# A change to a kernel

A Trainium2 kernel in raw Bass. Each change is traced through the code before it is run; then its result is given, and at the end why.

## The inputs

From the reference program:

~~~python
D_MODEL = 1024
BATCH = 1
SEQ = 256
DEPTH = 1
N_HEADS = 8
HEAD_DIM = 64
ATTN_WIDTH = N_HEADS * HEAD_DIM
ROPE_THETA = 10000.0
MOBA_BLOCK = 256
MOBA_TOPK = 3
Q_CHUNK = 64
SSM_GROUP_SIZE = 16
SSM_GROUPS = 32
SSM_WIDTH = SSM_GROUPS * SSM_GROUP_SIZE
SSM_STATE = 64
DT_MIN = 0.001
DT_MAX = 0.1
IN_WIDTH = SSM_WIDTH + 3 * ATTN_WIDTH + 2 * D_MODEL
N_EXPERTS = 32
TOP_K = 4
D_FF = D_MODEL
SWIGLU_ALPHA = 1.702
SWIGLU_LIMIT = 7.0
MOE_BLOCK = 128
NORM_EPS = 1e-6
NEG_INF = -1e30
DEPTH_2 = 4
N_MIXERS = 3
N_CONV_LAYERS = (DEPTH_2 + 2) // 3
N_POOL_LAYERS = (DEPTH_2 + 1) // 3
N_ATTN_LAYERS = DEPTH_2 // 3
CONV_WIDTH = 3
POOL_WINDOWS = (2, 4, 8, 16)
N_POOL_GROUPS = len(POOL_WINDOWS)
POOL_GROUP_CH = D_MODEL // N_POOL_GROUPS
HEAD_DIM_2 = 128
N_HEADS_2 = D_MODEL // (2 * HEAD_DIM_2)
Q_BLOCK = 128
NUM_BUCKETS = 32
MAX_DISTANCE = 128
D_FF_2 = ((8 * D_MODEL // 3 + 255) // 256) * 256
EPS = 1e-6
_drawn_inputs = setup_inputs
def setup_inputs(seed=0):
    out = dict(first_inputs(seed))
    for name, value in second_inputs(seed + 1).items():
        if name != "x":
            out[name + "_2"] = value
    return out
def setup_inputs(seed=0):
    import zlib
    import numpy as np
    out = dict(_drawn_inputs(seed))
    spreads = {}
    factors = {'ssm_lam_re': 8.0, 'b_gate': 8.0, 'b_up': 8.0, 'b_down': 8.0, 'lambda_k1_2': 8.0}
    for name, (base, spread) in spreads.items():
        noise = np.random.default_rng([zlib.crc32(name.encode()), seed]).standard_normal(out[name].shape)
        drawn = base * np.exp(spread * noise) if base else spread * noise
        out[name] = jnp.asarray(drawn.astype(out[name].dtype))
    for name, factor in factors.items():
        out[name] = (out[name] * factor).astype(out[name].dtype)
    return out
~~~

## The kernel

This version passes the check below. Parts that the changes do not touch are left out, as marked.

~~~python
from contextlib import ExitStack
import numpy as np
import concourse.bass as bass
from concourse import mybir
ALU = mybir.AluOpType
ACT = mybir.ActivationFunctionType
AX_X = mybir.AxisListType.X
F32 = mybir.dt.float32
F32R = mybir.dt.float32r
I32 = mybir.dt.int32
P = 128
T = 256
# ... lines 13 to 20 left out
E, TOPK, F = 32, 4, 1024
CAP = 64
HALF = 512
EXTRA = T * TOPK // CAP
BLOCKS = E + EXTRA + 1
# ... lines 26 to 33 left out
HEADS2, HD2 = 4, 128
# ... lines 35 to 39 left out
PIECE = 16 * P
SLOTS = 12
PRE_SLOTS = 8
RAW = 6
AHEAD = 4
EARLY = 1
EXPERT_PIECES = 12
# ... lines 47 to 49 left out
ARENA = 17300
# ... lines 51 to 53 left out
class Columns:
    def __init__(self):
        self.n, self.at = 0, {}
    def add(self, name, width):
        self.at[name] = (self.n, width)
        self.n += width
PAR = Columns()
for _name, _w in (("c", KC), ("ada_b", 6 * KC), ("norm_g", 4 * KC), ("lam_re", ST), ("lam_im", ST), ("log_dt", ST),
                  ("b_re", SC * P), ("b_im", SC * P), ("c_re", ST * 32), ("c_im", ST * 32), ("ssm_d", SC),
                  ("router_w", KC * E), ("router_b", E),
                  ("norm_g2", LAYERS * 4 * KC), ("conv_w", 2 * 3 * KC), ("pool_scale", KC), ("lambdas", 4),
                  ("subln", 2), ("rel_bias", HEADS2)):
    PAR.add(_name, _w)
CON = Columns()
for _name, _w in (("ident", P), ("ones", P), ("before", P), ("rotate", P), ("causal", P), ("flip", P),
                  ("inv_freq", 1), ("eps", 1), ("slot", CAP), ("block", BLOCKS),
# ... lines 70 to 86 left out
def constants():
    out = np.zeros((P, CON.n), np.float32)
    def put(name, value):
        at, w = CON.at[name]
        out[: value.shape[0], at:at + w] = value
# ... lines 92 to 105 left out
    put("eps", np.full((P, 1), EPS))
    put("slot", np.tile(np.arange(CAP), (P, 1)))
    put("block", np.tile(np.arange(BLOCKS), (P, 1)))
# ... lines 109 to 115 left out
        self.engine, self.sem, self.n, self.before = engine, sem, 0, 0
# ... lines 117 to 120 left out
ADA_FIRST = 4
ADA_GROUPS = 6 * D // 512
ADA_HEADS = 8
assert ADA_GROUPS == ADA_FIRST + ADA_HEADS
def order_ahead_of_experts():
    ada = [("w_ada", t) for t in range(2 * ADA_GROUPS)]
    order = ada[:2 * ADA_FIRST] + [("w_in", t) for t in range(8)]
    for n in range(HEADS):
        order.append(("w_in", 8 + n))
        if n < ADA_HEADS:
            order += ada[2 * (ADA_FIRST + n):2 * (ADA_FIRST + n) + 2]
    order += [("w_attn", 0), ("w_glu", 0), ("w_attn", 1), ("w_ssm", 0), ("w_ssm", 1)] + [("w_out", t) for t in range(4)]
    return order
PRE = order_ahead_of_experts()
FRONT_SPLITS = ("y_a", 0, 1, 2, "y_s", 3, 4, "h0", 5, "h1", 6)
N_PRE = len(PRE)
GATES_AT = 2 * ADA_FIRST + 8
ATTN_AT = GATES_AT + HEADS + 2 * ADA_HEADS
# ... lines 139 to 144 stand in the diff
FFN_HEAD, FFN_BODY, FFN_TRIPS, FFN_TAIL = 5, 6, (FC2 - 3) // 2, 4
LAYER_AT = [sum(MIXER_PIECES[:i]) + i * FFN_PIECES for i in range(LAYERS)]
N_LATE = sum(MIXER_PIECES) + LAYERS * FFN_PIECES
assert EXPERT_PIECES == SLOTS and FFN_BODY == RAW and EXPERT_PIECES == 2 * RAW and FFN_HEAD + FFN_BODY * FFN_TRIPS == FFN_PIECES - FFN_TAIL
MIXER_H, FFN_H = (0, 0, 3, 5), (1, 2, 4, 6)
REGIONS = ((0, 0), (0, 1), (1, 0), (1, 1))
BY_HALF = ((0, 0), (1, 0), (0, 1), (1, 1))
RESULTS = 2 * LAYERS + 1
def result_signals():
    table, n = [[("out_done", i + 1) for i in range(4)]], 4
    for layer in range(LAYERS):
        first, end = LAYER_AT[layer], LAYER_AT[layer] + MIXER_PIECES[layer]
        if layer == POOL_LAYER:
            table.append([("out_done", n + i + 1) for i in range(3)] + [("late_pieces_read", end)])
            n += 3
        else:
            table.append([("out_done", n + 1), ("late_pieces_read", end - 2), ("out_done", n + 2), ("late_pieces_read", end)])
# ... lines 162 to 170 left out
GAIN_ROW = [k + (k > POOL_RESULT) for k in range(RESULTS)]
GAIN_ROW[POOL_RESULT] += 1
POOL_ROW = POOL_RESULT
def gain_block(row):
    if row == 0:
        return 4 * LAYERS + 1
    if row == POOL_ROW:
        return 4 * LAYERS
    k = GAIN_ROW.index(row)
    return 4 * ((k - 1) // 2) + (1 if k % 2 else 3)
def late_fills(n):
    return n // RAW + 1
def build(nc, io):
    with ExitStack() as ctx:
        sems = {}
        def sem(name):
            if name not in sems:
                sems[name] = ctx.enter_context(nc.semaphore(name))
            return sems[name]
        def sb(name, shape, dt=F32):
            return ctx.enter_context(nc.sbuf_tensor(name, shape, dt))
        with nc.sbuf_tensor("ring", [P, SLOTS, PIECE], F32) as ring:
            pass
        ring_parts = sb("ring_parts", [P, SLOTS, PIECE], F32R)
        with nc.sbuf_tensor("x", [P, KC, T], F32) as x:
            pass
        x_parts = sb("x_parts", [P, KC * T], F32R)
# ... lines 198 to 218 stand in the diff
        subln = sb("subln", [P, 2])
        with nc.sbuf_tensor("arena", [P, ARENA], F32) as arena:
            pass
        arena_parts = sb("arena_parts", [P, ARENA], F32R)
        stats = sb("stats", [P, 16])
        line_dram = nc.dram_tensor("line_scratch", [HEADS2, 2 * T], F32, kind="Internal")
        gain_dram = nc.dram_tensor("gain_scratch", [(4 * LAYERS + 2) * KC, P], F32, kind="Internal")
        def shaped(v, dims):
            if len(dims) == 2:
                return v.rearrange("p (a b) -> p a b", b=dims[1])
            if len(dims) == 3:
                return v.rearrange("p (a b c) -> p a b c", b=dims[1], c=dims[2])
            return v
        def view(at, *dims):
            return shaped(arena[:, at:at + int(np.prod(dims))], dims)
        def parts(at, *dims):
            return shaped(arena_parts[:, at:at + int(np.prod(dims))], dims)
        def pa(name, *dims):
            at, w = PAR.at[name]
            return shaped(par[:, at:at + w], dims)
# ... lines 239 to 241 left out
        def across(v, n):
            return v.unsqueeze(2).broadcast_to([v.shape[0], v.shape[1], n])
        def along(v, n):
            return v.unsqueeze(1).broadcast_to([v.shape[0], n, v.shape[1]])
        mixed = view(0, KC, T)
        squares = view(2048, KC, T)
        ident, ones = co("ident"), co("ones")
        s_wre, s_wim, s_tmp, s_re = (view(n * 1024, 4, T) for n in range(4))
        s_im = view(16272, 4, T)
        u_s, q_a, k_a = view(4096, SC, T), view(5120, SC, T), view(6144, SC, T)
        v_a = view(7168, TT, HEADS * HD)
        y_s, y_a = view(8192, SC, T), view(9216, SC, T)
        gates = view(10240, 2 * KC, T)
        probs, probs_t = view(14336, 3 * P), view(14720, 3 * P)
        cos_t, sin_t, rope_t, rope_k = (view(15104 + n * T, T) for n in range(4))
        smx, sng, ssum, srec = (view(16128 + 2 * n, TT) for n in range(4))
        (ssm_dt, ssm_th, ssm_k, ssm_sa, ssm_ca, ssm_sin, ssm_cos, ssm_ar, ssm_r, lb_re, lb_im, f_re, f_im, ssm_den, ssm_a,
         ssm_b, pw_re, pw_im, pw_a, pw_b) = (view(10240 + n * ST, ST) for n in range(20))
        ssm_rad = view(16144, ST)
        ph_re = ring[:, 8:10, :].rearrange("p a (b t) -> p (a b) t", t=T)
        ph_im = ring[:, 10:12, :].rearrange("p a (b t) -> p (a b) t", t=T)
# ... lines 263 to 269 stand in the diff
        g_tok = view(12800, HALF)
        hg = view(8704, 4, 2, CAP)
        act_t = view(9216, 4, 2, CAP)
        sel_t = view(9728, T)
        wts_t = view(12288, T)
        act_e, e_s, e_u, e_g = (view(13312 + n * HALF, HALF) for n in range(4))
        sel = view(15360, TT, CAP)
        picked_r = parts(15488, P)
        sel_w = view(15616, TT, P)
        posm = view(16256, TT, E)
        wts = view(16320, TT, E)
        lg = view(16384, TT, E)
        msk = view(16448, TT, E)
        eqm = view(16512, TT, E)
        cum = view(16576, TT, E)
        top = view(16640, TT, 8)
        nv1, need, wsum_t, wrec = (view(16656 + 2 * n, TT) for n in range(4))
        cnt, extra, start, end_, exc = (view(16664 + n * E, E) for n in range(5))
        owner = view(16824, BLOCKS)
        ahead = view(16824 + BLOCKS, BLOCKS)
        ended = view(13312, BLOCKS, E)
        ada_parts = (ada_sum[:], diagonal[:].rearrange("p a i -> p (a i)"))
        spare = diagonal[:].rearrange("p a i -> p (a i)").rearrange("p (m t) -> p m t", t=T)
# ... lines 293 to 297 left out
        spread_t = lnv[:].rearrange("p (t i) -> p t i", i=P)
# ... lines 299 to 308 left out
        o_tok = view(12288, 2, TT, 2 * HD2)
        hank = view(14336, HEADS2, 384)
        p2 = (view(15872, 2, T), spare)
        p2a = view(16384, T)
        p2b = view(16640, T)
        p2t = (view(16896, TT, P), view(13312, TT, P))
        mx2, ng2, sm2 = (view(17152 + 4 * n, 2, 2) for n in range(3))
        rc2 = view(17164, 2)
        o_sum, o_ln, o_rstd = (view(17166 + 2 * n, TT) for n in range(3))
        f_g, f_s, f_u = (view(6144 + 512 * n, 2, T) for n in range(3))
        f_a = view(7680, 2, T)
        f_parts = tuple(parts(8192 + 1024 * n, 2, 2, T) for n in range(2))
        psum = ctx.enter_context(nc.psum_tensor("psum", [P, 8, 512], F32))
        def halves(b, n=1):
            return psum[:, b:b + n, :].rearrange("p a (m t) -> p (a m) t", t=T)
        y_a_parts = (parts(4096, SC, T), parts(5120, SC, T))
        y_s_parts = (parts(3072, SC, T), parts(8192, SC, T))
        h_parts = ((parts(12288, 4, T), parts(13312, 4, T)), (parts(10240, 4, T), parts(11264, 4, T)))
# ... lines 327 to 334 stand in the diff
        def low_part(engine, n):
            s = n % RAW
            return engine.tensor_tensor(ring_parts[:, s, :], ring[:, s, :], ring_parts[:, RAW + s, :], ALU.subtract)
        late = sem("late_pieces_read")
        def wide(half):
            return slice(HALF * half, HALF * half + HALF)
        def tok(t):
            return slice(P * t, P * t + P)
        def place_of(c):
            return 4 * (c // 4) + 2 * (c % 2) + (c % 4) // 2
        def side(half):
            return slice(CAP * half, CAP * half + CAP)
        def row(name, index):
            return io[name][bass.ds(index, 1), :, :].rearrange("a p n -> (a p) n")
        block = ctx.enter_context(nc.Block())
        @block.sync
        def _(sp):
            sp.dma_start(par[:], io["par"][:]).then_inc(sem("par_in"), 16)
            for n, (name, t) in enumerate(PRE):
                if n >= PRE_SLOTS:
                    sp.wait_ge(pieces, n + 1 - PRE_SLOTS)
                sp.dma_start(ring[:, n % PRE_SLOTS, :], io[name][t]).then_inc(full[n % PRE_SLOTS], 16)
                if n == 0:
                    sp.dma_start(x[:], io["x"][:]).then_inc(sem("x_in"), 16)
                    sp.dma_start(con[:], io["con"][:]).then_inc(sem("con_in"), 16)
                    sp.dma_start(pos_i[:], io["pos"][:]).then_inc(sem("pos_in"), 16)
            sp.wait_ge(sem("phases_read"), 1)
            last_use = [(i, i % PRE_SLOTS) for i in range(N_PRE - PRE_SLOTS, N_PRE)]
            last_use += [(ATTN_AT + 2 + i, PRE_SLOTS + i % 4) for i in (3, 4, 5, 6)]
# ... lines 364 to 379 stand in the diff
                sp.dma_start(ring[:, n % RAW, :], io[name][t]).then_inc(late_full[n % RAW], 16)
            for layer in range(LAYERS):
                n = LAYER_AT[layer]
                for t in range(MIXER_PIECES[layer]):
                    load_late(n + t, f"w_mix{layer}", t)
                n, t0 = n + MIXER_PIECES[layer], layer * FFN_PIECES
                for t in range(FFN_HEAD + FFN_BODY):
                    load_late(n + t, "w_ffn", t0 + t)
                with sp.Fori(1, FFN_TRIPS) as i:
                    for t in range(FFN_HEAD, FFN_HEAD + FFN_BODY):
                        sp.wait_ge(late, i * FFN_BODY + (n + t + 1 - RAW))
                        sp.dma_start(ring[:, (n + t) % RAW, :], row("w_ffn", i * FFN_BODY + (t0 + t))
                                     ).then_inc(late_full[(n + t) % RAW], 16)
                for t in range(FFN_PIECES - FFN_TAIL, FFN_PIECES):
                    load_late(n + t, "w_ffn", t0 + t)
            for i, (t, half) in enumerate(REGIONS):
                sp.wait_ge(sem("out_ready"), i + 1)
                cols = slice(4 * half, 4 * half + 4)
                sp.dma_start(io["out"][:, cols, tok(t)], x[:, cols, tok(t)]).then_inc(sem("out_written"), 16)
            sp.wait_ge(sem("out_written"), 4 * 16)
        @block.tensor
        def _(pe):
# ... lines 402 to 404 left out
            def blocks_of(slot):
                return ring[:, slot, :].rearrange("p (b c) -> p b c", c=P)
# ... lines 407 to 410 left out
            def slot_parts(n):
                return ring_parts[:, RAW + n % RAW, :], ring_parts[:, n % RAW, :]
            def norm_sums(b, chunks=range(KC)):
# ... lines 414 to 418 left out
                if c == KC - 1:
                    last.then_inc(sem("norm_sums"), 1)
                    at["norm"] += 1
            def next_slot():
                slot = at["piece"] % PRE_SLOTS
                pe.wait_ge(full[slot], 16 * (at["piece"] // PRE_SLOTS + 1))
# ... lines 425 to 427 left out
            norm_sums(6)
            pe.wait_ge(sem("lam2_ready"), 1)
            mm(psum[0:HEADS2, 5, 0:2 * T - 1], pa("rel_bias")[0:BUCKETS, :], co("bucket")[0:BUCKETS, :],
# ... lines 431 to 433 left out
            def conditioning(bank):
                for half in range(2):
                    slot = next_slot()
                    for k in range(4):
                        last = mm(psum[32 * k:32 * k + 32, bank, :], cond[:, 4 * half + k:4 * half + k + 1].broadcast_to([P, 32]),
                                  ring[:, slot, k * 512:(k + 1) * 512], start=half == 0, stop=half == 1,
                                  skip_group_check=True, tile_position=(0, 32 * k))
                    last.then_inc(pieces, 1)
# ... lines 442 to 451 left out
            def pair(src, ready=None):
# ... lines 453 to 464 left out
                last.then_inc(pieces, 1)
                at["pair"] += 1
            def ssm_in(part):
# ... lines 468 to 472 left out
                for m, w in enumerate((pa("b_re", SC, P), pa("b_im", SC, P))):
# ... lines 474 to 506 left out
            for half in range(2):
                slot = next_slot()
                for k in range(4 * half, 4 * half + 4):
                    for t in range(TT):
                        last = mm(psum[:, t, :], h[:, k, t * P:(t + 1) * P], ring[:, slot, (k % 4) * 512:(k % 4 + 1) * 512],
                                  start=k == 0, stop=k == KC - 1)
                last.then_inc(pieces, 1)
# ... lines 514 to 542 left out
            def gates_of(head):
# ... lines 544 to 549 left out
                last.then_inc(pieces, 1)
# ... lines 551 to 574 left out
            def quad(src, b):
# ... lines 576 to 580 left out
                last.then_inc(pieces, 1)
# ... lines 582 to 585 left out
            def split_quad(name, src, b, i):
# ... lines 587 to 593 left out
                last.then_inc(pieces, 1)
# ... lines 595 to 602 left out
            def end_pair(last):
                last.then_inc(pieces, 1)
# ... lines 605 to 628 left out
            for n in range(2):
# ... lines 630 to 633 left out
                norm_sums(6, (range(4), range(4, 6))[n])
            norm_sums(6, range(KC - 2, KC))
            norm_sums(7)
            def turn_x(t):
# ... lines 638 to 640 left out
                last.then_inc(sem("tokens_turned"), 1)
# ... lines 642 to 662 left out
            last.then_inc(sem("tokens_turned"), 1)
# ... lines 664 to 686 left out
            def expert_weights(n, expert):
                pe.wait_ge(full[n], expert * 16 + 16 * (fills_before[n] + 1))
                return ring[:, n, :]
            def hidden(which, expert):
                bank, at_ = 4 + which, 4 * which
                mm(psum[:, bank, :], picked_r, bias[:, which, :], start=True, stop=False, skip_group_check=True)
                for n in range(2):
                    w = [expert_weights(at_ + 2 * n + half, expert) for half in range(2)]
# ... lines 695 to 698 left out
                    last.then_inc(pieces, 2)
# ... lines 700 to 710 left out
            def down(b, expert):
                pe.wait_ge(sem("act_t_ready"), b + 1)
                for n in range(4):
# ... lines 714 to 720 left out
                    last.then_inc(pieces, 1)
# ... lines 722 to 741 left out
            turn(psum[0:KC, 7, 2 * P:3 * P], coef[:, 3, :], ident).then_inc(sem("tokens_turned"), 1)
# ... lines 743 to 751 left out
            for t in range(TT):
                for half in range(2):
                    last = mm(psum[:, 2 * t + half, :], wts_t[0:E, tok(t)], b_down[0:E, wide(half)],
# ... lines 755 to 760 left out
            pe.wait_ge(sem("tables"), 2)
            blocks = pe.value_load(nblk[0:1, 0:1], min_val=E, max_val=E + EXTRA)
            final = pe.value_load(nblk[0:1, 1:2], min_val=E - 1, max_val=E + EXTRA - 1)
            with pe.Fori(1, final) as b:
                expert = pe.value_load(etab[0:1, bass.ds(b, 1)], min_val=0, max_val=E - 1)
# ... lines 766 to 826 left out
            def two(pair_, *at_):
                return tuple(p[(slice(None),) + at_] for p in pair_)
# ... lines 829 to 875 left out
            def out_product(src, ready, first=KC - 2, between=None):
# ... lines 877 to 891 left out
                head, rest = range(0, first), range(first, KC)
# ... lines 893 to 901 left out
            def diff_attention(ready):
# ... lines 903 to 918 left out
                pe.wait_ge(sem("hankel_in"), 16 * HEADS2)
# ... lines 920 to 956 left out
                for n in range(HEADS2 * TT):
                    if n + 2 < HEADS2 * TT:
# ... lines 959 to 964 left out
                values(HEADS2 * TT - 1)
                turn_out(HEADS2 - 2)
                out_product(h2, (sem("o2_low"), 0), KC // 2, lambda: turn_out(HEADS2 - 1))
            def ffn(layer):
                n0 = at["late"]
                it = layer * FC2
                def hidden_pair(n, i, buf, more=0, first=False):
                    for half in range(2):
                        w = late_weights(n + half, more)
                        for k in range(KC):
                            if first and half == 0:
# ... lines 976 to 984 left out
                        if first and half == 0:
# ... lines 986 to 1000 left out
                hidden_pair(n0, it + 1, 0, first=True)
# ... lines 1002 to 1004 left out
                with pe.Fori(0, FFN_TRIPS) as i:
# ... lines 1006 to 1037 left out
        def _(act):
# ... lines 1039 to 1041 left out
            def rstd_of(b, dst=rstd):
                at["norm"] += 1
                act.wait_ge(sem("norm_sums"), at["norm"])
                if 1 < at["norm"] <= 4:
                    act.wait_ge(sem("rstd_used"), at["norm"] - 1)
                step(go(lnv[:], psum[:, b, 0:T], ACT.Ln, bias=co("eps"), scale=1.0 / D))
                go(dst[:], lnv[:], ACT.Exp, scale=-0.5).then_inc(sem("rstd_ready"), 1)
            def squares_of(src, waits=None):
                if at["norm"] >= 1:
                    act.wait_ge(sem("norm_sums"), at["norm"])
# ... lines 1052 to 1072 left out
            go(line[:, 0:2 * T - 1], psum[0:HEADS2, 5, 0:2 * T - 1], ACT.Copy).then_inc(sem("line_read"), 1)
            go(lam_e[:], psum[:, 7, 0:2], ACT.Exp).then_inc(sem("line_read"), 1)
            def conditioning_copy(n, bank, piece):
                act.wait_ge(pieces, piece + 2)
# ... lines 1077 to 1088 left out
            def pair_out(dst, piece, fn=ACT.Copy, scale=1.0, squared=None):
                act.wait_ge(pieces, piece + 1)
# ... lines 1091 to 1104 left out
            for t in range(TT):
                act.wait_ge(pieces, n)
# ... lines 1107 to 1122 left out
            def columns_out(head):
                if head >= 0:
                    act.wait_ge(sem("ada_summed"), ADA_FIRST + head + 1)
                    at_ = 4 * (ADA_FIRST + head)
                    go(ada[:].rearrange("p a c -> p (a c)")[:, at_:at_ + 4], psum[:, 1, 0:4], ACT.Copy).then_inc(sem("ada_read"), 1)
            for head in range(HEADS):
                softmax_exp(head)
                act.wait_ge(pieces, gates_at(head) + 1)
# ... lines 1131 to 1140 left out
            def piece_high(i):
                n = ATTN_AT + 2 + i
                act.wait_ge(full[n % PRE_SLOTS], 16 * (n // PRE_SLOTS + 1))
                if i >= 4:
                    act.wait_ge(pieces, n - 4 + 1)
# ... lines 1146 to 1151 left out
            for half in range(2):
                for which in range(2):
                    act.dma_start(bias_raw[side(half), which, :],
                                  io["bias"][:, which * F + half * HALF:which * F + (half + 1) * HALF]
# ... lines 1156 to 1160 left out
            act.wait_ge(pieces, ATTN_AT + 2)
# ... lines 1162 to 1175 left out
            act.wait_ge(sem("norm_sums"), at["norm"])
            for i in range(4):
                pair_out(mixed[:, 2 * i:2 * i + 2, :], n, scale=1.0 / 8, squared=squares[:, 2 * i:2 * i + 2, :])
                n += 1
                if i == 1:
                    act.wait_ge(sem("bias_in"), 4 * 16)
                    for at_ in (E, 3 * E):
                        go(high[at_:at_ + E], bias_raw[at_:at_ + E], ACT.Copy).then_inc(sem("bias_split"), 1)
                    for at_ in (0, 2 * E):
                        go(bias[at_:at_ + E], bias_raw[at_:at_ + E], ACT.Copy).then_inc(sem("bias_split"), 1)
                if i == 2:
                    act.wait_ge(sem("line_read"), 2)
                    act.dma_start(line_dram.ap()[:, 0:2 * T - 1], line[:, 0:2 * T - 1]).then_inc(sem("line_out"), 16)
# ... lines 1189 to 1195 left out
            def x_turned_out(t):
                act.wait_ge(sem("tokens_turned"), 2 * t + 1)
# ... lines 1198 to 1200 left out
            act.dma_start(b_down[0:E, :], io["bias"][0:E, 2 * F:3 * F]).then_inc(sem("b_down_in"), 16)
# ... lines 1202 to 1205 left out
            act.wait_ge(sem("tokens_turned"), 2)
# ... lines 1207 to 1215 left out
                go(g_tok, psum[:, 6, :], ACT.Copy).then_inc(sem("g_tok_ready"), 1)
            def turned_out(b):
                act.wait_ge(sem("g_turned"), b + 1)
                go(hg, psum[:, 6, :].rearrange("p (m h c) -> p m h c", h=2, c=CAP), ACT.Copy).then_inc(sem("hg_ready"), 1)
            act.preload_act_table_set("sigmoid_and_others")
            gathered_out(0)
            turned_out(0)
            def load_gain(row):
                if row >= RESULTS + 1:
                    return
                act.dma_start(gains[:, (row + 1) % 2, :], bass.AP(gain_dram, gain_block(row) * D, [[0, P], [1, D]])
                              ).then_inc(sem(f"gain_in{row % 2}"), 16)
            act.wait_ge(sem("tokens_turned"), 4)
            step(go(gains_t[:, 0:P], psum[:, 7, 0:P], ACT.Copy))
            step(go(gains_t[0:KC, P:3 * P], psum[0:KC, 7, P:3 * P], ACT.Copy))
            rows = 4 * LAYERS * KC
            act.dma_start(gain_dram.ap()[0:rows, :], gains_t[:, 0:P]).then_inc(sem("gain_out"), 16)
# ... lines 1233 to 1240 stand in the diff
                act.wait_ge(pieces, b * EXPERT_PIECES + (N_PRE + GATE_DONE))
                go(e_s, psum[:, 4, :], ACT.Sigmoid, scale=ALPHA).then_inc(sem("e_s_ready"), 1)
            def expert_turned(b):
                act.wait_ge(sem("act_turned"), b + 1)
                go(act_t, psum[:, 5, :].rearrange("p (m h c) -> p m h c", h=2, c=CAP), ACT.Copy
                   ).then_inc(sem("act_t_ready"), 1)
            def expert_result(b):
                act.wait_ge(pieces, b * EXPERT_PIECES + (N_PRE + EXPERT_PIECES))
                act.wait_ge(sem("scatter_done"), b + 1)
                go(y_tok, psum[:, 7, :], ACT.Copy).then_inc(sem("y_tok_ready"), 1)
            final = act.value_load(nblk[0:1, 1:2], min_val=E - 1, max_val=E + EXTRA - 1)
            with act.Fori(0, final) as b:
                expert_gate(b)
                gathered_out(b + 1)
                expert_turned(b)
                turned_out(b + 1)
                expert_result(b)
            g2 = pa("norm_g2", 4 * LAYERS, KC)
# ... lines 1259 to 1265 stand in the diff
                if n < RAW:
                    act.wait_ge(pieces, blocks * EXPERT_PIECES + (N_PRE + n + 1 - RAW))
# ... lines 1268 to 1273 stand in the diff
            for n in range(EARLY):
                late_first(n)
            expert_result(final)
            load_gain(1)
            at["result"] = at["x_norm"] = at["turned"] = 0
            def result_norm(bank, which=range(4)):
                k = at["result"]
                if 3 in which:
                    at["result"] += 1
                for i, (t, half) in enumerate(regions_of(k)):
                    if i not in which:
                        continue
                    name, count = RESULT_DONE[k][i]
                    act.wait_ge(sem(name), count)
                    go(unused, psum[:, bank + 2 * t + half, :], ACT.Square, accum_out=sum_sq[:, 2 * t + half:2 * t + half + 1]
                       ).then_inc(sem("result_squared"), 1)
                    act.wait_ge(sem("result_squared"), 4 * k + i + 1)
# ... lines 1291 to 1303 left out
            def next_gains():
                k = at["result"] - 1
                act.wait_ge(sem("mixed_ready"), 4 * k + 4)
                load_gain(GAIN_ROW[k] + 2)
                if k == POOL_RESULT:
                    load_gain(GAIN_ROW[k] + 1)
            def next_input(scales, bank, spread):
# ... lines 1311 to 1330 left out
                go(rstd_x[:], psum[:, spread, 0:T], ACT.Copy).then_inc(sem("rstd_x_ready"), 1)
            result_norm(0)
            for layer in range(LAYERS):
# ... lines 1334 to 1368 left out
                else:
# ... lines 1370 to 1401 left out
                    for i in range(HEADS2 * TT):
                        if i + 1 < HEADS2 * TT:
# ... lines 1404 to 1414 left out
                    head_high(HEADS2 - 3)
                    head_norm(HEADS2 - 1)
                    head_high(HEADS2 - 2)
                    head_high(HEADS2 - 1)
# ... lines 1419 to 1426 left out
                elif layer == 1:
                    act.wait_ge(sem("line_out"), 16)
                    for head in range(HEADS2):
                        act.dma_start(hank[:, head, :], bass.AP(line_dram, head * 2 * T, [[1, P], [1, 3 * P]])
# ... lines 1431 to 1447 left out
                with act.Fori(0, FFN_TRIPS) as i:
# ... lines 1449 to 1459 left out
                    late_first(m + 1)
                else:
                    late_first(m)
                    gate_silu(it + FC2)
                    late_first(m + 1)
                    hidden_first(it + FC2, 0)
                late_first(m + 2)
                late_first(m + 3)
                act.preload_act_table_set("natural_log_exp_and_others")
                result_norm(0)
            for i, (t, half) in enumerate(REGIONS):
                cols = slice(4 * half, 4 * half + 4)
                act.wait_ge(sem("xt_turned"), 4 * at["turned"] + i + 1)
                go(x[:, cols, tok(t)], psum[:, 4 + 2 * t + half, :].rearrange("p (c i) -> p c i", i=P), ACT.Copy
                   ).then_inc(sem("out_ready"), 1)
        @block.gpsimd
        def _(pool):
            pool.wait_ge(sem("bias_split"), 2)
# ... lines 1478 to 1483 stand in the diff
            step = Chain(dve, sem("dve_steps"))
            at = {"norm": 0}
            def tt(out, a, b, op):
                return v.tensor_tensor(out, a, b, op)
            def ts(out, a, s1, s2, op0, op1=ALU.bypass):
                return v.tensor_scalar(out, a, s1, s2, op0, op1)
            def stt(out, a, s, b, op0, op1):
                return v.scalar_tensor_tensor(out=out, in0=a, scalar=s, in1=b, op0=op0, op1=op1)
            def sine_args(angle, sin_arg, cos_arg, tmp):
                step(ts(tmp, angle, 1.0 / (2 * PI), ROUND, ALU.mult, ALU.add))
                step(ts(tmp, tmp, ROUND, None, ALU.subtract))
                step(stt(sin_arg, tmp, -TWO_PI_HI, angle, ALU.mult, ALU.add))
                step(stt(sin_arg, tmp, -TWO_PI_LO, sin_arg, ALU.mult, ALU.add))
                step(ts(cos_arg, sin_arg, PI / 2, None, ALU.add))
                step(ts(tmp, cos_arg, PI, 2 * PI, ALU.is_gt, ALU.mult))
                step(tt(cos_arg, cos_arg, tmp, ALU.subtract))
                step(ts(sin_arg, sin_arg, PI_IN, -PI_IN, ALU.min, ALU.max))
                return ts(cos_arg, cos_arg, PI_IN, -PI_IN, ALU.min, ALU.max)
# ... lines 1502 to 1553 left out
            ada_b, first = pa("ada_b"), 4 * ADA_FIRST
            dve.wait_ge(sem("ada_summed"), ADA_FIRST)
            step(tt(ada_cols[:, 0:first], psum[:, 4, 0:first], ada_b[:, 0:first], ALU.add))
            g = pa("norm_g", 4, KC)
            step(stt(coef[:, 0, :], ada[:, 1, :], 1.0, g[:, 0, :], ALU.add, ALU.mult))
            def add_to_x(src, scales):
# ... lines 1560 to 1568 left out
                for c in range(KC):
                    last = stt(src[:, c, :], src[:, c, :], scales[:, c:c + 1], rstd[:], ALU.mult, ALU.mult)
# ... lines 1571 to 1579 left out
            def to_h(scales, ready, dst=None):
                at["norm"] += 1
                dve.wait_ge(sem("rstd_ready"), at["norm"])
                for c in range(KC):
                    stt(h[:, c, :] if dst is None else dst(c), x[:, c, :], scales[:, c:c + 1], rstd[:], ALU.mult, ALU.mult
# ... lines 1585 to 1712 left out
            def merge_attention(i):
                dve.wait_ge(pieces, ATTN_AT + 2 * i + 1)
# ... lines 1715 to 1726 left out
            for i in range(2):
                dve.wait_ge(pieces, ATTN_AT + 3 + i + 1)
# ... lines 1729 to 1735 left out
            step(tt(ada_cols[:, first:], ada_cols[:, first:], ada_b[:, first:], ALU.add))
# ... lines 1737 to 1784 left out
            v.tensor_copy(starts[:], start).then_inc(sem("tables"), 1)
            step(tt(ended, across(co("block"), E), along(end_, BLOCKS), ALU.is_ge))
            step(v.tensor_reduce(owner, ended, AX_X, ALU.add))
            step(tt(ended, ended, along(extra, BLOCKS), ALU.mult))
# ... lines 1789 to 1793 left out
            ts(nblk[:, 1:2], end_[:, E - 1:E], -1.0, None, ALU.add).then_inc(sem("tables"), 1)
            dve.wait_ge(sem("tables"), 2)
            dve.wait_ge(sem("line_read"), 2)
            ts(lam[:], lam_e[:, 0:1], lam_e[:, 1:2], LAMBDA_INIT, ALU.subtract, ALU.add)
            blocks = dve.value_load(nblk[0:1, 0:1], min_val=E, max_val=E + EXTRA)
            def expert_of(b):
                return dve.value_load(etab[0:1, bass.ds(b, 1)], min_val=0, max_val=E - 1)
            def select(b, e):
                for t in range(TT):
                    last = ts(sel[:, t, :], co("slot"), basetab[:, bass.ds(b, 1)], posm[:, t, bass.ds(e, 1)],
# ... lines 1804 to 1818 left out
            def expert_product(b):
                dve.wait_ge(pieces, b * EXPERT_PIECES + (N_PRE + UP_DONE))
# ... lines 1821 to 1828 left out
            final = dve.value_load(nblk[0:1, 1:2], min_val=E - 1, max_val=E + EXTRA - 1)
            with dve.Fori(0, final) as b:
                moe.before, moe.n = b * MOE_STEPS, 0
                e_next = expert_of(b + 1)
                weigh(b, bass.ds(expert_of(b), 1))
# ... lines 1834 to 1838 left out
                pick(bass.ds(e_next, 1))
# ... lines 1840 to 1855 left out
            def add_result(bank, which=range(4)):
                k = at["result"]
                row = GAIN_ROW[k]
# ... lines 1859 to 1862 left out
                for i, (t, half) in enumerate(regions_of(k)):
# ... lines 1864 to 1867 left out
                    if i == 0:
                        dve.wait_ge(sem(f"gain_in{row % 2}"), 16 * (row // 2 + 1))
                    tt(mix[:, t, wide(half)], src, gains[:, (row + 1) % 2, wide(half)], ALU.mult).then_inc(sem("mixed_ready"), 1)
# ... lines 1871 to 1895 left out
            for layer in range(LAYERS):
# ... lines 1897 to 1912 left out
                elif layer == 2:
                    next_input(g2[:, 4 * layer, :], 4)
                    factor()
                    for i in range(8):
                        late_second(n + i + AHEAD)
                        dve.wait_ge(late, n + i + 1)
                        stt((q2, k2)[i // 4][:, 2 * (i % 4):2 * (i % 4) + 2, :], halves(i % 2), HD2 ** -0.5 if i < 4 else 1.0,
                            along(rstd_x[:], 2), ALU.mult, ALU.mult).then_inc(sem("qk_read"), 1)
# ... lines 1921 to 1939 left out
                    for i in range(HEADS2 * TT):
                        if i + 1 < HEADS2 * TT:
# ... lines 1942 to 1954 left out
                    head_scale(HEADS2 - 2)
                    head_low(HEADS2 - 3)
                    head_scale(HEADS2 - 1)
                    head_low(HEADS2 - 2)
                    head_low(HEADS2 - 1)
# ... lines 1960 to 1963 left out
                else:
# ... lines 1965 to 1974 left out
                    for j in range(4):
                        for i in range(3):
# ... lines 1977 to 1985 left out
                            tt(stage[:, i, :, :], halves((3 * j + i) % 2), along(rstd_x[:], 2), ALU.mult
# ... lines 1987 to 2016 left out
                def gate_pair(count, i, buf):
                    dve.wait_ge(late, count)
                    tt(f_g, halves(4 + buf), along(rstd_x[:], 2), ALU.mult).then_inc(sem("f_g_ready"), 1)
                def up_pair(count, i, buf):
                    dve.wait_ge(late, count)
                    tt(f_u, halves(6 + buf), along(rstd_x[:], 2), ALU.mult).then_inc(sem("f_u_ready"), 1)
# ... lines 2023 to 2029 left out
                for i in range(2):
                    late_second(n + AHEAD + 2 * i)
                    gate_pair(n + 2 * i + 1, it + 1 + i, i)
                    late_second(n + AHEAD + 2 * i + 1)
                    up_pair(n + 2 * i + 2, it + 1 + i, i)
                    if i:
                        late_second(n + AHEAD + 4)
                    hidden_second(it + 1 + i, i)
                p = n + FFN_HEAD
                with dve.Fori(0, FFN_TRIPS) as i:
                    for buf in range(2):
                        late_second(p + AHEAD + 3 * buf, i)
                        gate_pair(i * FFN_BODY + (p + 3 * buf + 1), i * 2 + (it + 3 + buf), buf)
                        late_second(p + AHEAD + 3 * buf + 1, i)
                        up_pair(i * FFN_BODY + (p + 3 * buf + 2), i * 2 + (it + 3 + buf), buf)
                        late_second(p + AHEAD + 3 * buf + 2, i)
                        hidden_second(i * 2 + (it + 3 + buf), buf)
# ... lines 2047 to 2053 stand in the diff
                    tt(raw, raw, scale.unsqueeze(2).broadcast_to([P, KC, 2, P]), ALU.mult).then_inc(sem("pool_scaled"), 1)
                    up_pair(p - FFN_TAIL + 2, it + FC2, 0)
                    late_second(p)
                    hidden_second(it + FC2, 0)
                    late_second(p + 1)
                else:
                    late_second(p)
                    gate_pair(p - FFN_TAIL + 1, it + FC2, 0)
                    late_second(p + 1)
                    up_pair(p - FFN_TAIL + 2, it + FC2, 0)
                    hidden_second(it + FC2, 0)
                late_second(p + 2)
                if layer != POOL_LAYER - 1:
                    late_second(p + 3)
            add_result(0)
def pieces_by_column(w):
    k, n = w.shape
    b = w.reshape(k // P, P, n // P, P).transpose(2, 0, 1, 3).reshape(-1, 16, P, P)
    return b.transpose(0, 2, 1, 3).reshape(-1, P, PIECE)
def pieces_by_row(w):
    k, n = w.shape
    b = w.reshape(k // P, P, n // P, P).transpose(0, 2, 1, 3).reshape(-1, 16, P, P)
    return b.transpose(0, 2, 1, 3).reshape(-1, P, PIECE)
def chunks(v):
    v = v.reshape(*v.shape[:-1], -1, P)
# ... lines 2079 to 2083 left out
def kernel(**inputs):
# ... lines 2085 to 2088 left out
    par = np.zeros((P, PAR.n), np.float32)
    def put(name, value):
        at, w = PAR.at[name]
        par[: value.shape[0], at:at + w] = value.reshape(value.shape[0], w)
# ... lines 2093 to 2098 left out
    for name in ("b_re", "b_im"):
# ... lines 2100 to 2113 left out
    arrays["bias"] = np.tile(np.concatenate([a[n][0] for n in ("b_gate", "b_up", "b_down")], 1), (2, 1))
# ... lines 2115 to 2120 left out
    arrays["par"] = par
# ... lines 2122 to 2125 left out
    arrays["w_ada"] = a["ada_w"][0].reshape(2, 4, P, ADA_GROUPS, 512).transpose(3, 0, 2, 1, 4).reshape(-1, P, PIECE)
# ... lines 2127 to 2132 left out
    w_exp = np.empty((E, EXPERT_PIECES, P, PIECE), np.float32)
    for name, at in (("w_gate", GATE_AT), ("w_up", UP_AT)):
        w = a[name][0].reshape(E, 2, 4, P, 2, HALF).transpose(4, 0, 1, 3, 2, 5).reshape(2, E, 2, P, PIECE)
        for half in range(2):
            w_exp[:, at[half]:at[half] + 2] = w[half]
    w_exp[:, DOWN_AT:] = a["w_down"][0].reshape(E, 4, 2, P, D).transpose(0, 1, 3, 2, 4).reshape(E, 4, P, PIECE)
    arrays["w_exp"] = w_exp.reshape(E * EXPERT_PIECES, P, PIECE)
    for layer in range(LAYERS):
        if layer == 1:
            w = a["pool_w_2"][0].reshape(4, 2, P, 2, P).transpose(2, 0, 3, 1, 4).reshape(1, P, PIECE)
# ... lines 2143 to 2146 left out
        else:
            conv = a["conv_w_in_2"][layer // 3]
            b, c, hx = (pieces_by_column(conv[:, i * D:(i + 1) * D]) for i in range(3))
            w = np.concatenate([np.stack([c, hx, b], 1).reshape(12, P, PIECE), pieces_by_column(a["conv_w_out_2"][layer // 3])])
# ... lines 2151 to 2155 left out
    w_ffn = np.empty((LAYERS, FFN_PIECES, P, PIECE), np.float32)
# ... lines 2157 to 2159 left out
        for n, (which, i) in enumerate(order):
            w_ffn[layer, n] = three[which][i]
    arrays["w_ffn"] = w_ffn.reshape(LAYERS * FFN_PIECES, P, PIECE)
# ... lines 2163 to 2165 left out
    for name, v in arrays.items():
        io[name] = nc.dram_tensor("in_" + name, v.shape, mybir.dt.from_np(v.dtype), kind="ExternalInput").ap()
# ... lines 2168 to 2171 left out
~~~

## The check

Each version is built for the chip and then run in the instruction-level simulator with its race detector on. The run must end, and the outputs must be finite and agree with the reference within bounds. A version can fail by a data race, a semaphore race, a deadlock, NaN or inf, wrong values, a read of memory that it has not written, or a refusal by the build. The simulator fills memory that was never written with NaN and refuses most reads of bytes that still belong to an earlier tile.

## Change 1, to the kernel above

~~~diff
--- before.py
+++ after.py
@@ -139,6 +139,7 @@
 def gates_at(head):
     return GATES_AT + head + 2 * min(head, ADA_HEADS)
 GATE_AT, UP_AT, DOWN_AT = (0, 4), (2, 6), 8
+STAGED = 6
 EXPERT_ORDER = (0, 4, 1, 5, 2, 6, 3, 7, 8, 9, 10, 11)
 GATE_DONE, UP_DONE = 4, 8
 MIXER_PIECES = (16, 1, 16, 16)
@@ -198,21 +199,23 @@
         h = sb("h", [P, KC, T])
         par = sb("par", [P, PAR.n])
         con = sb("con", [P, CON.n])
+        with nc.sbuf_tensor("front_rows", [P, PIECE], F32) as front_rows:
+            pass
         pos_i = sb("pos_i", [P, T], I32)
+        diagonal = sb("diagonal", [P, 4, P])
+        rstd = sb("rstd", [P, T])
+        rstd_x = sb("rstd_x", [P, T])
+        lnv = sb("lnv", [P, T])
+        line = sb("line", [HEADS2, 2 * T])
         ada = sb("ada", [P, 6, KC])
         cond_e = sb("cond_e", [P, KC])
         cond = sb("cond", [P, KC])
-        diagonal = sb("diagonal", [P, 4, P])
         ada_sum = sb("ada_sum", [P, 4 * P])
         coef = sb("coef", [P, 4, KC])
-        rstd = sb("rstd", [P, T])
-        rstd_x = sb("rstd_x", [P, T])
-        lnv = sb("lnv", [P, T])
         etab = sb("etab", [P, BLOCKS], I32)
         basetab = sb("basetab", [P, BLOCKS])
         starts = sb("starts", [P, E], I32)
         nblk = sb("nblk", [P, 2], I32)
-        line = sb("line", [HEADS2, 2 * T])
         lam2 = sb("lam2", [P, 2])
         lam_e = sb("lam_e", [P, 2])
         lam = sb("lam", [P, 1])
@@ -263,7 +266,7 @@
         bias_raw = view(14336, 2, HALF)
         bias = parts(4096, 2, HALF)
         strips = view(15104, T)
-        b_down = view(2 * F, F)
+        b_down = view(3 * F, F)
         high = parts(8192, 2, HALF)
         h_tok = view(6144, TT, D)
         y_tok = view(8192, HALF)
@@ -327,8 +330,17 @@
         def front_piece(i):
             slot = (ATTN_AT + 2 + i) % PRE_SLOTS
             return ring_parts[:, PRE_SLOTS + i % 4, :], ring_parts[:, slot, :], ring[:, slot, :]
+        ssm_at = PAR.at["b_re"][0]
+        staging = ((par[:, ssm_at:ssm_at + PIECE],),
+                   (view(10240, PIECE),),
+                   (view(5120, PIECE // 2), view(2048, PIECE // 2)),
+                   (x[:].rearrange("p k t -> p (k t)"),),
+                   (h[:].rearrange("p k t -> p (k t)"),),
+                   (front_rows[:],))
+        staged_in = [sem(f"staged_in{s}") for s in range(STAGED)]
         full = [sem(f"weights_in{s}") for s in range(SLOTS)]
-        late_full = [sem(f"late_weights_in{s}") for s in range(RAW)]
+        late_full = staged_in
+        staged_total = [16 * 2 * (E - 1) * len(buffers) for buffers in staging]
         pieces = sem("pieces_read")
         late_high, late_low = sem("late_weights_high"), sem("late_weights_low")
         fills_before = [sum(n % PRE_SLOTS == s for n in range(N_PRE)) for s in range(SLOTS)]
@@ -364,16 +376,36 @@
             for i, n in sorted(last_use):
                 sp.wait_ge(pieces, i + 1)
                 sp.dma_start(ring[:, n, :], io["w_exp"][EXPERT_ORDER[n]]).then_inc(full[n], 16)
-            sp.wait_ge(sem("tables"), 1)
-            with sp.Fori(1, E) as e:
-                first = sp.value_load(starts[0:1, bass.ds(e, 1)], min_val=1, max_val=BLOCKS)
-                for n in range(EXPERT_PIECES):
-                    sp.wait_ge(pieces, first * EXPERT_PIECES + (N_PRE + n + 1 - EXPERT_PIECES))
-                    sp.dma_start(ring[:, n, :], row("w_exp", e * EXPERT_PIECES + EXPERT_ORDER[n])).then_inc(full[n], 16)
+            def stage_piece(e, n):
+                at_ = 0
+                for part in staging[n % STAGED]:
+                    width = part.shape[1]
+                    sp.dma_start(part, row("w_exp", e * EXPERT_PIECES + EXPERT_ORDER[n])[:, at_:at_ + width]
+                                 ).then_inc(staged_in[n % STAGED], 16)
+                    at_ += width
+            stage_piece(1, 0)
+            stage_piece(1, 1)
+            sp.wait_ge(sem("norm_sums"), 3)
+            stage_piece(1, 2)
+            sp.wait_ge(sem("tokens_turned"), 3)
+            sp.wait_ge(sem("line_out"), 16)
+            for n in range(3, STAGED):
+                stage_piece(1, n)
+            with sp.Fori(1, E - 1) as e:
+                for n in range(STAGED):
+                    sp.wait_ge(full[n], e * 16 + 16 * (fills_before[n] + 1))
+                    stage_piece(e, n + STAGED)
+                for n in range(STAGED):
+                    sp.wait_ge(full[n + STAGED], e * 16 + 16 * (fills_before[n + STAGED] + 1))
+                    stage_piece(e + 1, n)
+            for n in range(STAGED):
+                sp.wait_ge(full[n], (E - 1) * 16 + 16 * (fills_before[n] + 1))
+                stage_piece(E - 1, n + STAGED)
             sp.wait_ge(sem("tables"), 2)
             blocks = sp.value_load(nblk[0:1, 0:1], min_val=E, max_val=E + EXTRA)
             def load_late(n, name, t):
                 if n < RAW:
+                    sp.wait_ge(full[n + STAGED], (E - 1) * 16 + 16 * (fills_before[n + STAGED] + 1))
                     sp.wait_ge(pieces, blocks * EXPERT_PIECES + (N_PRE + n + 1 - EXPERT_PIECES))
                 else:
                     sp.wait_ge(late, n + 1 - RAW)
@@ -1233,8 +1265,6 @@
             for i in range(2):
                 act.dma_start(gain_dram.ap()[rows + i * KC:rows + (i + 1) * KC, :], gains_t[0:KC, (i + 1) * P:(i + 2) * P]
                               ).then_inc(sem("gain_out"), 16)
-            act.wait_ge(sem("gain_out"), 3 * 16)
-            load_gain(0)
             act.wait_ge(sem("tables"), 2)
             blocks = act.value_load(nblk[0:1, 0:1], min_val=E, max_val=E + EXTRA)
             def expert_gate(b):
@@ -1259,7 +1289,8 @@
             def late_first(n, i=None):
                 if n >= N_LATE:
                     return
-                s, arrived, read = n % RAW, 16 * late_fills(n), n + 1 - RAW
+                s, read = n % RAW, n + 1 - RAW
+                arrived = staged_total[s] + 16 * late_fills(n)
                 if n == LAYER_AT[POOL_LAYER]:
                     act.wait_ge(sem("pool_scaled"), 1)
                 act.wait_ge(late_full[s], arrived if i is None else i * 16 + arrived)
@@ -1268,6 +1299,8 @@
                 else:
                     act.wait_ge(late, read if i is None else i * FFN_BODY + read)
                 go(ring_parts[:, RAW + s, :], ring[:, s, :], ACT.Copy).then_inc(late_high, 1)
+            act.wait_ge(sem("gain_out"), 3 * 16)
+            load_gain(0)
             expert_gate(final)
             expert_turned(final)
             act.preload_act_table_set("natural_log_exp_and_others")
@@ -1478,6 +1511,18 @@
             for at_ in (E, 3 * E):
                 nc.gpsimd.tensor_tensor(bias[at_:at_ + E], bias_raw[at_:at_ + E], high[at_:at_ + E], ALU.subtract
                                         ).then_inc(sem("bias_ready"), 1)
+            pool.wait_ge(sem("tables"), 1)
+            with pool.Fori(1, E) as e:
+                first = pool.value_load(starts[0:1, bass.ds(e, 1)], min_val=1, max_val=BLOCKS)
+                for n in range(EXPERT_PIECES):
+                    buffers = staging[n % STAGED]
+                    pool.wait_ge(staged_in[n % STAGED], e * (32 * len(buffers)) - (16 * len(buffers) if n < STAGED else 0))
+                    pool.wait_ge(pieces, first * EXPERT_PIECES + (N_PRE + n + 1 - EXPERT_PIECES))
+                    at_ = 0
+                    for part in buffers:
+                        width = part.shape[1]
+                        nc.gpsimd.tensor_copy(ring[:, n, at_:at_ + width], part).then_inc(full[n], 16 * width // PIECE)
+                        at_ += width
         @block.vector
         def _(dve):
             v = nc.vector
@@ -2047,7 +2092,7 @@
                 p = n + FFN_PIECES
                 if layer == POOL_LAYER - 1:
                     gate_pair(p - FFN_TAIL + 1, it + FC2, 0)
-                    dve.wait_ge(late_full[p % RAW], 16 * late_fills(p))
+                    dve.wait_ge(late_full[p % RAW], staged_total[p % RAW] + 16 * late_fills(p))
                     dve.wait_ge(sem(f"gain_in{POOL_ROW % 2}"), 16 * (POOL_ROW // 2 + 1))
                     raw = ring[:, p % RAW, :].rearrange("p (a k c) -> p a k c", k=2, c=P)
                     scale = gains[:, (POOL_ROW + 1) % 2, :].rearrange("p (a c) -> p a c", c=P)
~~~

### Trace

1. Hunks in order.
- `STAGED = 6`.
- `front_rows` takes an address and frees it; `pos_i, diagonal, rstd, rstd_x, lnv, line` now follow `con` directly.
- `b_down` moves from arena 2048 to 3072.
- `staging` names six buffers. `late_full` becomes `staged_in`, with `staged_total` as its base.
- SP fills the staging buffers; its late loads gain a wait on `full`.
- ACT's `gain_out` wait and `load_gain(0)` move behind the expert loop.
- `late_first` and one DVE wait add `staged_total`.
- Pool copies staging into `ring` and increments `full`.

2. Overlay sizes. `front_rows` is 2048 words. What follows it is 256 (`pos_i`) + 512 (`diagonal`) + 3*256 (`rstd`, `rstd_x`, `lnv`) + 512 (`line`, whose four-partition tile reserves its bytes on every partition) = 2048. The overlay ends exactly at the end of `line`; `ada` and `cond` stay outside. In `par`, `b_re` and `b_im` are 4*128 each and `c_re`, `c_im` 16*32 each, again 2048, so `ssm_d` and `router_b` survive. The front tensors are reordered rather than enlarged.

3. Do the first two staged pieces overwrite live data? SP has passed `sp.wait_ge(pieces, i + 1)` for i up to N_PRE-1, so PE has finished every front matmul. The SSM parameters feed `y_s`, which feeds `w_ssm`, all earlier. Arena 10240..12288 held `gates` and the second `h_parts`; these feed `w_out`, the last entries of `PRE`. Among printed MoE views, `sel_t` ends at 9984 and `wts_t` starts at 12288. Nothing printed collides.

4. Piece 2 goes to 5120..6144 and 2048..3072. The first held `q_a` and attention parts, consumed before N_PRE; `bias` ends at 5120 and `h_tok` starts at 6144. The second is `squares` chunks 0..3, read by `norm_sums`. The increment fires only at `c == KC - 1`, and the third call is `norm_sums(7)`, so `wait_ge(sem("norm_sums"), 3)` covers both the writes and the reads of those squares. `b_down` at 3072..4096 is disjoint from the staged half. Its own DMA sits on ACT after `pair_out`; most of the exact lines between, 1189 to 1200, are left out, but old and new places are both `squares` space.

5. Pieces 3, 4, 5 go over `x`, `h` and the front rows after `tokens_turned` 3 and `line_out` 16. Is `x` still needed? `x_turned_out(t)` waits 2t+1, so count 3 is the second turn of `x`, which reads `x` last among printed lines; the final `out` path rewrites `x` from PSUM. By the ACT waits 1, 2, 3, 4, `h` is turned at 2. The router's own reads of `h` lie in omitted PE lines, so their place cannot be checked. `rstd` and `lnv` serve norm 3, which precedes `h`; `diagonal` served the ada sums; `line` is read by the DMA counted in `line_out`. `spare`, `rstd_x` and `spread_t` appear in the late layers only, as far as printed.

6. Staging handshake, buffer 0. SP stages (1,0): `staged_in[0]` is 16. Pool at e=1, n=0 waits 1*32-16 = 16, copies, adds 16 to `full[0]`. SP at e=1 waits `full[0]` ≥ 16+16*(fills+1): PRE fills, expert 0, expert 1, exact. It stages (1,6), reaching 32; Pool at n=6 waits 32. SP waits `full[6]`, then stages (2,0), reaching 48 = 2*32-16. Middle e=15, n=6: 480 on both sides. Last: the loop ends at e=30 having staged (31,0..5); the tail waits `full[n]` for 31 and stages (31,6..11), total 992 = 16*2*31. The last expert is complete.

7. Buffer 2 has two parts. Each piece adds 32; Pool at e=1 waits 64-32 = 32, then 64 at n=8. Both DMAs must finish, since no other DMA on that semaphore is in flight. The Trainium skill, in DMA: Bandwidth & Descriptors, warns that a shared count is unsafe with two transfers in flight if an intermediate value is used; here only the whole sum is. Pool adds 16*1024//2048 = 8 twice, and both PE and SP wait for the full 16, so neither can pass after half a copy.

8. Can different increments meet one wait on `full`? Expert 0's DMA adds 16; Pool's next increment follows `pool.wait_ge(pieces, first * EXPERT_PIECES + ...)`, with first ≥ 1, hence PE's read of that slot. For expert e+1, slot n also needs SP to stage it, which follows SP's wait on expert e. So SP's and PE's waits precede the next increments. That same `pieces` wait also protects the old ring contents from the copy.

9. Late loads share `staged_in`. For n < 6, SP waits `full[n + STAGED]` for expert 31, so Pool's last wait on that semaphore is over before the late DMA increments it. ACT's `arrived` is 992+16 for piece 0 and 1984+16 for piece 2; the DVE pool-scaling wait uses the same base. The dynamic trips add `i * 16` as before. Each late fill remains one DMA, so the increment matches.

10. Deadlock. Pool's earlier bias work ends without needing staging. SP's new front waits depend on PE and ACT work that uses already loaded pieces. Pool copies 0..11 in the order PE consumes slots, and SP refills in that order. Each link waits on an older item, so no cycle closes. `tables` ≥ 1 moved to Pool with the read of `starts`; the DVE copy's completion increments it.

11. Operand legality. Pool's operands are FP32 SBUF on equal partitions; the Trainium skill, in GPSIMD Engine Reference, warns about cross-core reads between consecutive Pool instructions, but these copies read DMA-written bytes under a semaphore. An increment above one already exists on a matmul, `then_inc(pieces, 2)`.

12. Moved `load_gain(0)`: the read of `gain_dram` still follows `gain_out` 48, and DVE's wait on `gain_in0` follows it. Behind the loop, PE's `b_down` matmuls are long finished. The delayed `gain_out` wait lengthens the source life of `gains_t`, whose place is left out. Late writes to the staged areas follow `pieces` counts that PE reaches only after waiting on expert 31's `full`, so Pool's reads are ordered before them.

13. Weighing: no printed count or address fails. The riskiest access is the staging DMA over `x`, `h` and the front rows while the MoE prologue runs, closed by `sp.wait_ge(sem("tokens_turned"), 3)` together with `line_out`. Left over are unseen readers of `h` and the place of `gains_t`; a race there would be the likeliest failure. The forecast is a pass.

Verdict before the run: it passes the check (chance of passing: 77 in 100).

### Result

The version passed the check. It also gave the right result on a Trainium2 chip.

## Why change 1 passed

A near version failed with a semaphore race:

~~~text
SemaphoreRace: SP (I-334) increments semaphore 100:staged_in0 from 992 to 1008 and is not ordered after Pool (I-9375)'s wait for it >= 992, which can be met by SP (I-307) (incremented it to 992) and also by this update: on hardware the wait may pass after either.
~~~

From that version to this one:

~~~diff
--- before.py
+++ after.py
@@ -406,4 +406,5 @@
             def load_late(n, name, t):
                 if n < RAW:
+                    sp.wait_ge(full[n + STAGED], (E - 1) * 16 + 16 * (fills_before[n + STAGED] + 1))
                     sp.wait_ge(pieces, blocks * EXPERT_PIECES + (N_PRE + n + 1 - EXPERT_PIECES))
                 else:
@@ -2092,5 +2093,5 @@
                 if layer == POOL_LAYER - 1:
                     gate_pair(p - FFN_TAIL + 1, it + FC2, 0)
-                    dve.wait_ge(late_full[p % RAW], 16 * late_fills(p))
+                    dve.wait_ge(late_full[p % RAW], staged_total[p % RAW] + 16 * late_fills(p))
                     dve.wait_ge(sem(f"gain_in{POOL_ROW % 2}"), 16 * (POOL_ROW // 2 + 1))
                     raw = ring[:, p % RAW, :].rearrange("p (a k c) -> p a k c", k=2, c=P)
~~~

The weakest place is the reuse `late_full = staged_in`: one semaphore counts the staged expert pieces and the late weights. Pool's last wait on `staged_in[0]` is for expert 31, n = 6: 31 * 32 = 992. SP's `stage_piece(31, 6)` supplies that value, and the first late load lifts the count to 1008.

The older guard in `load_late` waits on `pieces` for `blocks * EXPERT_PIECES + (N_PRE + 1 - EXPERT_PIECES)`, which is one piece read in the last block. Nothing printed makes that read follow Pool's wait for n = 6. The added `sp.wait_ge(full[n + STAGED], (E - 1) * 16 + ...)` does: expert 31's increment of `full[6]` comes from Pool's copy, issued after Pool's wait passed.

The near version lacks this line, and its message names that pair: SP's 992 to 1008 against Pool's wait for >= 992. The rule for a `>=` wait on DMA increments, as here, is that an increment which the wait did not count must be ordered after the wait or after the increments that the wait counted. The Trainium skill's page on DMA gives the chip-side reason: two DMAs in flight on one semaphore can fill a count early, so Pool might copy a piece that has not fully landed (not run on a chip).

The near version's other difference, the DVE wait, is not named by the message.

The trace in hindsight. The forecast was right. Step 9 decided it: "SP waits `full[n + STAGED]` for expert 31, so Pool's last wait on that semaphore is over". Steps 6 and 7 recount correctly (16, 32, 48, 480, 992; two increments of 8).

Step 4 is false in "the third call is `norm_sums(7)`". Among the printed calls it is the fifth executed; it makes the third increment, since the calls over chunks 0 to 3 and 4 to 5 do not reach `KC - 1`. Its conclusion stands.

Step 3 says too much in "PE has finished every front matmul": `pieces` at N_PRE covers the matmuls that read the `PRE` pieces, while `norm_sums(7)` runs after them, which is why step 4 needs its own wait. What step 3 concludes about the first two buffers does not depend on this.

Step 5 rested partly on left-out lines, in "`h` is turned at 2" and the router's reads of `h`; step 12 on the unseen place of `gains_t`. The pass settles both doubts for the simulator, and the chip run gave the right result.

To carry over. When a change lets a second stream of DMAs reuse a semaphore, take the first stream's last waiter and find a wait that orders the second stream's first increment after it or after the increments that it counted; a progress count on another engine, such as `pieces`, need not do so.
